# A change to a kernel

A Trainium2 kernel in Tile for eight cores. Each change is traced through the code before it is run; then its result is given, and at the end why.

## The inputs

From the reference program:

~~~python
D_MODEL = 1024
BATCH = 1
SEQ = 512
DEPTH = 2
GRID_W = 64
CTX_LEN = 256
Q_BLOCK = 128
ROPE_THETA = 10000.0
EPS = 1e-6
GQA_HEADS = 6
GQA_KV_HEADS = 2
GQA_HEAD_DIM = 64
GQA_WIDTH = GQA_HEADS * GQA_HEAD_DIM
DIFF_HEADS = 4
DIFF_QK_DIM = 32
DIFF_V_DIM = 64
DIFF_WIDTH = DIFF_HEADS * DIFF_V_DIM
MLA_HEADS = 6
MLA_NOPE = 64
MLA_ROPE = 32
MLA_V = 64
MLA_Q_RANK = 192
MLA_KV_RANK = 128
MLA_WIDTH = MLA_HEADS * MLA_V
MIX_WIDTH = GQA_WIDTH + DIFF_WIDTH + MLA_WIDTH
IN_SIZES = (
    GQA_HEADS * GQA_HEAD_DIM,
    GQA_KV_HEADS * GQA_HEAD_DIM,
    GQA_KV_HEADS * GQA_HEAD_DIM,
    2 * DIFF_HEADS * DIFF_QK_DIM,
    2 * DIFF_HEADS * DIFF_QK_DIM,
    DIFF_HEADS * DIFF_V_DIM,
    MLA_Q_RANK,
    MLA_KV_RANK,
    MLA_ROPE,
    GQA_WIDTH,
    DIFF_WIDTH,
    MLA_WIDTH,
)
IN_COLS = int(sum(IN_SIZES))
IN_SPLITS = tuple(int(s) for s in np.cumsum(IN_SIZES)[:-1])
DEEPNORM_ALPHA = (2.0 * DEPTH) ** 0.25
DEEPNORM_BETA = (8.0 * DEPTH) ** -0.25
def setup_float32(seed: int = 0) -> dict:
    key = jax.random.key(0)
    ks = jax.random.split(key, 21)
    def nrm(k, shape, s):
        return jax.random.normal(k, shape, jnp.float32) * s
    def gain(k, shape):
        return 1.0 + 0.02 * jax.random.normal(k, shape, jnp.float32)
    return {
        "x": nrm(ks[0], (BATCH, SEQ, D_MODEL), 1.0),
        "c": nrm(ks[1], (BATCH, D_MODEL), 1.0),
        "ctx": nrm(ks[2], (BATCH, CTX_LEN, D_MODEL), 1.0),
        "c_ctx": nrm(ks[3], (D_MODEL,), 1.0),
        "w_ada": nrm(ks[4], (DEPTH, D_MODEL, 3 * D_MODEL), 0.5 * D_MODEL ** -0.5),
        "b_ada": nrm(ks[5], (DEPTH, 3 * D_MODEL), 0.02),
        "w_in": nrm(ks[6], (DEPTH, D_MODEL, IN_COLS), D_MODEL ** -0.5),
        "gqa_q_g": gain(ks[7], (DEPTH, GQA_HEAD_DIM)),
        "gqa_k_g": gain(ks[8], (DEPTH, GQA_HEAD_DIM)),
        "diff_lq1": nrm(ks[9], (DEPTH, DIFF_QK_DIM), 0.1),
        "diff_lk1": nrm(ks[10], (DEPTH, DIFF_QK_DIM), 0.1),
        "diff_lq2": nrm(ks[11], (DEPTH, DIFF_QK_DIM), 0.1),
        "diff_lk2": nrm(ks[12], (DEPTH, DIFF_QK_DIM), 0.1),
        "diff_subln_g": gain(ks[13], (DEPTH, DIFF_V_DIM)),
        "mla_q_g": gain(ks[14], (DEPTH, MLA_Q_RANK)),
        "w_uq": nrm(ks[15], (DEPTH, MLA_Q_RANK, MLA_HEADS * (MLA_NOPE + MLA_ROPE)), MLA_Q_RANK ** -0.5),
        "mla_kv_g": gain(ks[16], (DEPTH, MLA_KV_RANK)),
        "w_ukv": nrm(ks[17], (DEPTH, MLA_KV_RANK, MLA_HEADS * (MLA_NOPE + MLA_V)), MLA_KV_RANK ** -0.5),
        "w_out": nrm(ks[18], (DEPTH, MIX_WIDTH, D_MODEL), DEEPNORM_BETA * MIX_WIDTH ** -0.5),
        "ln_g": gain(ks[19], (DEPTH, D_MODEL)),
        "ln_b": nrm(ks[20], (DEPTH, D_MODEL), 0.02),
    }
def setup_float32(seed=0):
    import zlib
    import numpy as np
    out = dict(_drawn_inputs(seed))
    spreads = {}
    factors = {'ctx': 6.198,
     'c_ctx': 3.474,
     'b_ada': 8.0,
     'gqa_q_g': 8.0,
     'gqa_k_g': 8.0,
     'diff_lq1': 8.0,
     'diff_lk1': 8.0,
     'diff_lq2': 8.0,
     'diff_lk2': 8.0,
     'diff_subln_g': 8.0,
     'mla_q_g': 8.0,
     'w_uq': 8.0,
     'mla_kv_g': 8.0,
     'w_ukv': 4.22}
    for name, (base, spread) in spreads.items():
        noise = np.random.default_rng([zlib.crc32(name.encode()), seed]).standard_normal(out[name].shape)
        drawn = base * np.exp(spread * noise) if base else spread * noise
        out[name] = __import__('jax').numpy.asarray(drawn.astype(out[name].dtype))
    for name, factor in factors.items():
        out[name] = (out[name] * factor).astype(out[name].dtype)
    return out
def setup_inputs():
    return {k: jnp.asarray(v).astype(jnp.bfloat16) for k, v in setup_float32(0).items()}
~~~

## The kernel

This version passes the check below. Parts that the changes do not touch are left out, as marked.

~~~python
import contextlib
import math
import numpy as np
import concourse.bass as bass
from concourse import mybir
F32 = mybir.dt.float32
BF = mybir.dt.bfloat16
FH = mybir.dt.float16
ALU = mybir.AluOpType
AF = mybir.ActivationFunctionType
AX = mybir.AxisListType
CORES = ("core_a", "core_b", "hbm")
ALPHA = 4.0 ** 0.25
EPS = 1e-6
SG, SD, SM = 64 ** -0.5, 32 ** -0.5, 96 ** -0.5
NT = 96
SRC = ((0, 64), (64, 96))
ET = mybir.EngineType
def input_shard_spec():
    return {
        "x": (None, CORES, None),
        "ctx": (None, CORES, None),
        "w_ada": (None, None, CORES),
        "b_ada": (None, CORES),
    }
def _rope_tables():
    out = np.zeros((8, NT, 256), np.float32)
    for r in range(8):
        for dim, base in ((64, 0), (32, 128)):
            half = dim // 2
            fr = (np.float32(10000.0) ** (-np.arange(0, half, 2, dtype=np.float32) / np.float32(half))).astype(np.float32)
            row = np.full((64,), r, np.float32)[:, None] * fr[None]
            col = np.arange(64, dtype=np.float32)[:, None] * fr[None]
            C = np.ones((NT, dim), np.float32)
            S = np.zeros((NT, dim), np.float32)
            C[:64] = np.concatenate([np.cos(row), np.cos(row), np.cos(col), np.cos(col)], 1)
            S[:64] = np.concatenate([-np.sin(row), np.sin(row), -np.sin(col), np.sin(col)], 1)
            out[r, :, base:base + dim] = C
            out[r, :, base + dim:base + 2 * dim] = S
        out[r, :, 192:256] = out[r, :, 128:192] * np.float32(SD)
    return out
def kernel(tc, ins, outs):
    nc = tc.nc
    V, A, G, T = nc.vector, nc.scalar, nc.gpsimd, nc.tensor
    groups = [list(range(8))]
    pid = nc.sync.partition_id()
    es = contextlib.ExitStack()
    cp = es.enter_context(tc.tile_pool(name="cp", bufs=1))
    wp = es.enter_context(tc.tile_pool(name="wp", bufs=1))
    lp = es.enter_context(tc.tile_pool(name="lp", bufs=1))
    sp = es.enter_context(tc.tile_pool(name="sp", bufs=3))
    ps = es.enter_context(tc.psum_pool(name="ps", bufs=2))
    def psA(name, dt=F32):
        return ps.tile([128, 2, 512 if dt == F32 else 1024], dt, name=name, tag="A")
    def psT(name, dt=F32):
        return ps.tile([128, 512 if dt == F32 else 1024], dt, name=name, tag="T", bufs=1)
    def psH(name, dt=F32):
        return ps.tile([128, 512 if dt == F32 else 1024], dt, name=name, tag="H", bufs=1)
    def psO(name, dt=F32):
        return ps.tile([128, 512 if dt == F32 else 1024], dt, name=name, tag="O")
    def allgather(triples, stream):
        with tc.collective(replica_groups=groups, shared_outs=[t[0] for t in triples], sems=len(triples),
                           stream=stream) as cc:
            for sem, (dst, src, pat, sizes) in zip(cc.sems, triples):
                cc.remote_dma_broadcast_einops(dst, src, remote_sem=sem, repeat=pat, **({"sizes": sizes} if sizes else {}))
            for sem, (dst, _, _, _) in zip(cc.sems, triples):
                cc.wait_inc(sem, 16, acquire=[dst])
    es.enter_context(tc.manual_schedule(engines={ET.PE, ET.DVE, ET.Activation, ET.SP}))
    A.preload_act_table_set("natural_log_exp_and_others")
    identf = cp.tile([128, 128], F32, name="identf")
    idt = nc.inline_tensor(np.eye(128, dtype=np.float32), "identc")
    c16 = cp.tile([16, 128], BF, name="c16")
    xb = cp.tile([NT, 1024], BF, name="xb")
    bada = cp.tile([128, 2, 3], BF, name="bada")
    tabs = cp.tile([NT, 256], F32, name="tabs")
    tabd = nc.inline_tensor(_rope_tables(), "ropetabs")
    C64, S64, C32, S32, C32s, S32s = (tabs[:, a:b] for a, b in
                                     ((0, 64), (64, 128), (128, 160), (160, 192), (192, 224), (224, 256)))
    SMALL = (("gqa_q_g", 64), ("gqa_k_g", 64), ("mla_q_g", 192), ("mla_kv_g", 128), ("diff_subln_g", 64),
             ("diff_lq1", 32), ("diff_lq2", 32), ("diff_lk1", 32), ("diff_lk2", 32))
    SOFF = {}
    off = 0
    for nm, n in SMALL:
        SOFF[nm] = (off, off + n)
        off += n
    srow = cp.tile([1, 2, 640], BF, name="srow")
    lnr = cp.tile([32, 128], BF, name="lnr")
    Wkv = wp.tile([128, 8, 1120], BF, name="Wkv")
    Wq = wp.tile([128, 8, 640], BF, name="Wq")
    Wg = wp.tile([128, 8, 1024], BF, name="Wg", tag="Wg")
    wuq = wp.tile([128, 2, 576], BF, name="wuq")
    wukv = wp.tile([128, 768], BF, name="wukv")
    wo = wp.tile([128, 8, 1024], BF, name="wo")
    win = [ins["w_in"][i].rearrange("(k p) c -> p k c", p=128) for i in range(2)]
    dma = nc.sync.dma_start
    def load_wada(i):
        w = wp.tile([128, 8, 384], BF, name=f"wada{i}", tag="wada")
        dma(out=w[:], in_=ins["w_ada"][i].rearrange("(k p) c -> p k c", p=128))
        return w
    def load_kv(i, k0, k1):
        dma(out=Wkv[:, k0:k1, 0:256], in_=win[i][:, k0:k1, 384:640])
        dma(out=Wkv[:, k0:k1, 256:1120], in_=win[i][:, k0:k1, 896:1760])
    def load_q(i):
        dma(out=Wq[:, :, 384:640], in_=win[i][:, :, 640:896])
        dma(out=Wq[:, :, 0:384], in_=win[i][:, :, 0:384])
    def load_g(i, a, b):
        dma(out=Wg[:, :, a:b], in_=win[i][:, :, 1760 + a:1760 + b])
    def load_ukv(i):
        dma(out=wuq[:, 0, :], in_=ins["w_uq"][i, 0:128, :])
        dma(out=wuq[0:64, 1, :], in_=ins["w_uq"][i, 128:192, :])
        dma(out=wukv[:], in_=ins["w_ukv"][i])
    def load_o(i):
        dma(out=wo[:], in_=ins["w_out"][i].rearrange("(k p) c -> p k c", p=128))
    def pace(after_ap, *tile_aps, eng=None):
        for ap in tile_aps:
            (A.copy if eng is A else (eng or G).tensor_copy)(ap, after_ap)
    dma(out=identf[:], in_=idt[:, :])
    dma(out=c16[0:8, :], in_=ins["c"][0, :].rearrange("(k p) -> k p", p=128))
    dma(out=c16[8:16, :], in_=ins["c_ctx"][:].rearrange("(k p) -> k p", p=128))
    dma(out=xb[0:64, :], in_=ins["x"][0])
    dma(out=xb[64:96, :], in_=ins["ctx"][0])
    wadas = [load_wada(0), None]
    dma(out=bada[:], in_=ins["b_ada"][:, :].rearrange("l (t p) -> p l t", p=128))
    load_kv(0, 0, 3)
    dma(out=tabs[:], in_=tabd[bass.ds(pid, 1)].rearrange("a t c -> (a t) c"))
    for j, nm in enumerate(("ln_g", "ln_b")):
        dma(out=lnr[j * 16:j * 16 + 16, :], in_=ins[nm][:, :].rearrange("l (k p) -> (l k) p", p=128))
    onesd = cp.tile([128, 128], FH, name="onesd")
    G.memset(onesd[:], 1.0 / 256)
    ones1 = cp.tile([1, NT], BF, name="ones1")
    G.memset(ones1[:], 1.0)
    onet = cp.tile([128, 1], F32, name="onet")
    G.memset(onet[:], 1.0)
    epst = cp.tile([128, 1], F32, name="epst")
    G.memset(epst[:], EPS)
    QG = cp.tile([128, 6 * NT], FH, name="QG")
    V.memset(QG[:], 0.0)
    QD = cp.tile([128, 8 * NT], FH, name="QD")
    mqTa = cp.tile([128, 2 * NT], FH, name="mqTa")
    mqTb = cp.tile([128, 2 * NT], FH, name="mqTb")
    QP = cp.tile([128, 6 * NT], FH, name="QP")
    KPE = cp.tile([128, 8, NT], FH, name="KPE")
    V.memset(mqTb[:], 0.0)
    V.memset(QP[:], 0.0)
    V.memset(KPE[96:128], 0.0)
    V.memset(wuq[64:128, 1, :], 0.0)
    V.memset(QD[:], 0.0)
    for nm, n in SMALL:
        a, b = SOFF[nm]
        nc.gpsimd.dma_start(out=srow[:, :, a:b], in_=ins[nm][:, :].rearrange("l n -> (l n)").rearrange("(o l n) -> o l n", o=1, l=2))
    identb = cp.tile([128, 128], BF, name="identb")
    V.tensor_copy(identb[:], identf[:])
    identh = cp.tile([128, 128], FH, name="identh")
    V.tensor_copy(identh[:], identf[:])
    wrm = cp.tile([128, 512], BF, name="wrm")
    V.memset(wrm[:], 0.0)
    def warm(n, bank=None):
        pw = (bank or psO)("pw")
        pw = pw[:, 0, :] if bank is psA else pw
        for _ in range(n):
            T.matmul(pw[:, 0:512], wrm[:, 0:128], wrm[:], start=True, stop=True)
    def split(src, hi, lo, eng=None):
        A.copy(hi, src)
        (eng or V).tensor_tensor(lo, src, hi, ALU.subtract)
    def rsqrt_act(out, in_, scale, p):
        A.activation(out, in_, AF.Ln, scale=scale, bias=epst[0:p, :])
        A.activation(out, out, AF.Exp, scale=-0.5)
    def sigmoid_act(out, in_, p):
        A.activation(out, in_, AF.Exp, scale=-1.0)
        A.activation(out, out, AF.Ln, bias=onet[0:p, :])
        A.activation(out, out, AF.Exp, scale=-1.0)
    pc = psT("pc", BF)
    T.transpose(pc[:, 0:16], c16[:], identb[0:16, 0:16])
    cf = cp.tile([128, 16], F32, name="cf")
    sigmoid_act(cf[:], pc[:, 0:16], 128)
    V.tensor_tensor(cf[:], cf[:], pc[:, 0:16], ALU.mult)
    csp = cp.tile([128, 2, 16], FH, name="csp")
    split(cf[:], csp[:, 0, :], csp[:, 1, :])
    cview = csp[:].rearrange("p h (s k) -> p k h s", s=2)
    mmine = [cp.tile([128, 3, 2], F32, name=f"mmine{i}") for i in range(2)]
    hold0 = {}
    def mod_mm(i):
        hold0[i] = pm = psH(f"pm{i}")
        for t in range(3):
            o = pm[:, t * 4:t * 4 + 4]
            for k in range(8):
                T.matmul(o, wadas[i][:, k, t * 128:(t + 1) * 128], cview[:, k], start=(k == 0), stop=(k == 7))
    def mod_ev(i):
        pmv = hold0[i][:, 0:12].rearrange("p (t h s) -> p t h s", h=2, s=2)
        msum = cp.tile([128, 3, 2], F32, name=f"msum{i}")
        V.tensor_tensor(msum[:], pmv[:, :, 0, :], bada[:, i, :].unsqueeze(2).to_broadcast([128, 3, 2]), ALU.add)
        V.tensor_tensor(mmine[i][:], pmv[:, :, 1, :], msum[:], ALU.add)
    def mod_gather(i):
        mall = cp.tile([128, 8, 6], F32, name=f"mall{i}")
        allgather([(mall[:], mmine[i][:].rearrange("p t s -> p (t s)"), "R p f -> S p R f", None)], f"m{i}")
        return mall
    def mod_views(i, mall):
        mall1 = cp.tile([128, 8, 6], F32, name=f"mallp{i}")
        V.tensor_scalar(mall1[:], mall[:], 1.0, None, ALU.add)
        v0, v1 = (t[:].rearrange("p r (t s) -> p s (r t)", s=2) for t in (mall, mall1))
        return (lambda a, b, s: v0[:, s, a:b], lambda a, b, s: v1[:, s, 8 + a:8 + b], lambda a, b, s: v0[:, s, 16 + a:16 + b])
    U = cp.tile([128, 8, NT], F32, name="U")
    Uh = cp.tile([128, 8, 2, NT], FH, name="Uh")
    def ln_mm(pst, k, n):
        T.matmul(pst[:, 0:2 * n], onesd[:], Uh[:, k, :, 0:n], start=(k == 0), stop=(k == 7))
    def ln_finish(pst, n):
        mu = sp.tile([128, NT], F32, name="mu", bufs=2)
        A.mul(mu[:, 0:n], pst[:, 0:n], 0.25)
        mu2 = sp.tile([128, NT], F32, name="mu2", bufs=2)
        V.tensor_tensor(mu2[:, 0:n], mu[:, 0:n], mu[:, 0:n], ALU.mult)
        va = sp.tile([128, NT], F32, name="va", bufs=2)
        V.scalar_tensor_tensor(va[:, 0:n], pst[:, n:2 * n], 4.0, mu2[:, 0:n], ALU.mult, ALU.subtract)
        V.tensor_scalar(va[:, 0:n], va[:, 0:n], 0.0, None, ALU.max)
        rs = sp.tile([128, NT], F32, name="rs", bufs=2)
        rsqrt_act(rs[:, 0:n], va[:, 0:n], 1.0, 128)
        return mu[:, 0:n], rs[:, 0:n]
    st = cp.tile([NT, 2, 6], F32, name="lnst")
    for c in range(2):
        V.bn_stats(st[:, c, :], xb[:, c * 512:(c + 1) * 512])
    mv = cp.tile([NT, 2], F32, name="lnmv")
    V.bn_aggr(mv[:], st[:].rearrange("p a b -> p (a b)"))
    rs0 = cp.tile([NT, 1], F32, name="rs0")
    rsqrt_act(rs0[:], mv[:, 1:2], 1.0, NT)
    xh = lp.tile([NT, 1024], F32, name="xh", tag="U2")
# ... lines 225 to 231 left out
    mod_ev(0)
    malls = [mod_gather(0), None]
    nrm = cp.tile([128, 8, NT], F32, name="nrm")
    pace(malls[0][0:1, 0, 0:1], Wkv[0:1, 3, 0:1])
# ... lines 236 to 240 left out
    def tables_mm(li, pcs):
        T.matmul(pcs[0:NT, 0:512], ones1[:], srow[:, li, 0:512], start=True, stop=True)
        return pcs
    def tables_mm2(li, pcl):
        T.matmul(pcl[0:NT, 0:128], ones1[:], srow[:, li, 512:640], start=True, stop=True)
        return pcl
    def make_tables(li, pcs):
        lam_init = 0.8 - 0.6 * math.exp(-0.3 * li)
        for nm, n in (("gCq", 64), ("gSq", 64), ("gCk", 64), ("gSk", 64), ("mqg", 192), ("kvg", 128), ("sub_g", 64)):
            tb[nm] = lp.tile([NT, n], F32, name=nm)
# ... lines 251 to 259 left out
    def make_tablesA(li, pcs):
        lam_init = 0.8 - 0.6 * math.exp(-0.3 * li)
        a, b = SOFF["mla_kv_g"]
        A.copy(tb["kvg"][:], pcs[0:NT, a:b])
        a, b = SOFF["mla_q_g"]
        A.mul(tb["mqg"][:], pcs[0:NT, a:b], SM)
        a, b = SOFF["diff_subln_g"]
        A.mul(tb["sub_g"][:], pcs[0:NT, a:b], 1.0 - lam_init)
    def make_tables2(li, pcl):
        lam_init = 0.8 - 0.6 * math.exp(-0.3 * li)
        tb["nlam"] = lp.tile([NT, 1], F32, name="nlam")
        lkv = sp.tile([NT, 64], F32, name="lkv", bufs=1)
        V.tensor_copy(lkv[:], pcl[0:NT, 64:128])
        lpr = sp.tile([NT, 2, 32], F32, name="lpr", bufs=1)
        V.tensor_tensor(lpr[:].rearrange("p a n -> p (a n)"), pcl[0:NT, 0:64], lkv[:], ALU.mult)
        ls = sp.tile([NT, 2], F32, name="ls")
        V.tensor_reduce(ls[:], lpr[:], AX.X, ALU.add)
        le = sp.tile([NT, 2], F32, name="le")
        A.activation(le[:], ls[:], AF.Exp)
        V.tensor_tensor(tb["nlam"][:], le[:, 1:2], le[:, 0:1], ALU.subtract)
        V.tensor_scalar(tb["nlam"][:], tb["nlam"][:], -lam_init, None, ALU.add)
    mods = [mod_views(0, malls[0]), None]
    hh_ = cp.tile([128, 8, NT], FH, name="hhi")
    hl_ = cp.tile([128, 8, NT], FH, name="hlo")
    hf = cp.tile([128, 8, NT], F32, name="hf")
    def make_h(md, src, c0, c1, ctx_eng):
        sh, sc, _ = md
        n = c1 - c0
        for s, (ta, tb_) in enumerate(SRC):
            e = ctx_eng if s else V
            w_ = tb_ - ta
            o = hf[:, c0:c1, ta:tb_]
            e.tensor_tensor(o, src[:, :, ta:tb_], sc(c0, c1, s).unsqueeze(2).to_broadcast([128, n, w_]), ALU.mult)
            e.tensor_tensor(o, o, sh(c0, c1, s).unsqueeze(2).to_broadcast([128, n, w_]), ALU.add)
        A.copy(hh_[:, c0:c1, :], hf[:, c0:c1, :])
        G.tensor_tensor(hl_[:, c0:c1, :], hf[:, c0:c1, :], hh_[:, c0:c1, :], ALU.subtract)
    lnT = cp.tile([128, 32], F32, name="lnT")
    ax = cp.tile([128, 8, NT], F32, name="ax")
    def rope(dst, z, Ct, St, H, D, n):
        q = D // 4
        t1 = sp.tile([NT, 384], F32, name="rt1", bufs=2)
        t2 = sp.tile([NT, 384], F32, name="rt2", bufs=2)
        v1 = t1[0:n, 0:H * D].rearrange("p (h d) -> p h d", d=D)
        V.tensor_tensor(v1, z.rearrange("p (h d) -> p h d", d=D), Ct[0:n].unsqueeze(1).to_broadcast([n, H, D]), ALU.mult)
        t2v = t2[0:n, 0:H * D].rearrange("p (h f a q) -> p a h f q", h=H, f=2, a=2)
        zv = z.rearrange("p (h f a q) -> p a h f q", h=H, f=2, a=2)
        Sv = St[0:n].rearrange("p (f a q) -> p a f q", f=2, a=2)
        for ab in range(2):
            V.tensor_tensor(t2v[:, ab], zv[:, 1 - ab], Sv[:, ab].unsqueeze(1).to_broadcast([n, H, 2, q]), ALU.mult)
        V.tensor_tensor(dst, t1[0:n, 0:H * D], t2[0:n, 0:H * D], ALU.add)
    def ssq(z, H, D, acc, n):
        junk = sp.tile([NT, 192], F32, name="junk", bufs=2)
        for h in range(H):
            A.activation(junk[0:n, 0:D], z[:, h * D:(h + 1) * D], AF.Square, accum_out=acc[:, h:h + 1])
    uqn = cp.tile([128, 2, 384], BF, name="uqn")
    wuk = cp.tile([128, 384], BF, name="wuk")
    hold = {}
    def weight_prep():
        G.tensor_copy(uqn[:].rearrange("p c (h d) -> p c h d", d=64),
                      wuq[:].rearrange("p c (h d) -> p c h d", d=96)[:, :, :, 0:64])
        pwk = psH("pwk", BF)
        for b in range(2):
            for j in range(3):
                T.transpose(pwk[b * 64:b * 64 + 64, j * 128:(j + 1) * 128],
                            wukv[:].rearrange("p (h d) -> p h d", d=128)[:, 2 * j + b, 0:64], identb[:])
        hold["pwk"] = pwk
    def weight_ev():
        A.copy(wuk[:], hold["pwk"][:, 0:384])
    for li in range(2):
# ... lines 329 to 345 left out
        def kv_mm(zt, c0, c1, k, stop):
            T.matmul(zt[:, 0:c1 - c0], hh_[:, k, :], Wkv[:, k, c0:c1], start=(k == 0), stop=stop)
# ... lines 348 to 360 left out
        mineA = lp.tile([NT, 384], FH, name="mineA")
        mineB = lp.tile([NT, nv], FH, name=f"mineB{li}", tag="mineB")
        KS = lp.tile([NT, 5, 128], FH, name="KS")
        KP = lp.tile([NT, 96], FH, name="KP")
        gk = lp.tile([NT, 128], F32, name="gk")
        kvn = lp.tile([NT, 128], F32, name="kvn")
        kpe = lp.tile([NT, 32], F32, name="kpe")
        mqn = lp.tile([NT, 192], F32, name="mqn")
        mqs = lp.tile([NT, 2, 192], FH, name="mqs")
        kss = sp.tile([NT, 4], F32, name="kss")
        krs = sp.tile([NT, 4], F32, name="krs")
        mKA = lp.tile([128, 5 * NT], FH, name="mKA")
        mKP = lp.tile([96, NT], FH, name="mKP")
        KA = lp.tile([128, 8, 3 * NT], FH, name="KA")
        KM = lp.tile([128, 8, 2 * NT], FH, name="KM")
        Vt = lp.tile([128, 6, 384], FH, name="Vt")
        Vm = lp.tile([128, 6, nv], FH, name=f"Vm{li}", tag="Vm")
        QS3 = lp.tile([NT, 256], FH, name="QS3")
        zqs = lp.tile([NT, 384], F32, name="zqs")
# ... lines 380 to 392 left out
        A.copy(mKA[:, 0:3 * NT], ptA[:, 0:3 * NT])
        allgather([(KA[:], mKA[:, 0:3 * NT], "R p f -> S p R f", None),
                   (Vt[:], mineA[:], "R (k t) c -> S (R t) k c", {"k": 6})], f"ka{li}")
        zq = psH("pzq")[0:nq, :]
# ... lines 397 to 428 left out
        def q0_pe():
            hold["pt4"] = pt4 = psT("pt4", FH)
            for j in range(2):
                T.transpose(pt4[:, j * nq:(j + 1) * nq], mqs[0:nq, j, 0:128], identh[0:nq, 0:nq])
            for j in range(2):
                T.transpose(pt4[0:64, (2 + j) * nq:(3 + j) * nq], mqs[0:nq, j, 128:192], identh[0:nq, 0:nq])
        def q0_ev():
            pt4 = hold["pt4"]
            V.tensor_copy(mqTa[:, 0:2 * nq], pt4[:, 0:2 * nq])
            V.tensor_copy(mqTb[0:64, 0:2 * nq], pt4[0:64, 2 * nq:4 * nq])
        def kb_pe():
            hold["ptB"] = ptB = psT("ptB", FH)
            for s in range(2):
                T.transpose(ptB[:, s * NT:(s + 1) * NT], KS[:, 3 + s, :], identh[0:NT, 0:NT])
            T.transpose(ptB[0:96, 2 * NT:3 * NT], KP[:], identh[0:NT, 0:NT])
        def kb_A():
            ptB = hold["ptB"]
            A.copy(mKA[:, 3 * NT:5 * NT], ptB[:, 0:2 * NT])
            A.copy(mKP[:], ptB[0:96, 2 * NT:3 * NT])
            allgather([(KM[:], mKA[:, 3 * NT:5 * NT], "R p f -> S p R f", None),
                       (KPE[0:96], mKP[:], "R p f -> S p R f", None),
                       (Vm[:], mineB[:], "R (k t) c -> S (R t) k c", {"k": 6})], f"km{li}")
        KAv = KA[:].rearrange("p r (s t) -> p r s t", t=NT)
        KMv = KM[:].rearrange("p r (s t) -> p r s t", t=NT)
        gq = lp.tile([NT, 384], F32, name="gq")
        gqt = lp.tile([NT, 384], F32, name="gqt")
        gqs = lp.tile([NT, 384], F32, name="gqs")
        qrs = sp.tile([NT, 6], F32, name="qrs")
        def gqa_pre():
            n = nq
            z = zqs[0:n]
            G.tensor_tensor(gqs[0:n], z, z, ALU.mult)
            g3 = gq[0:n].rearrange("p (h d) -> p h d", d=64)
            G.tensor_tensor(g3, z.rearrange("p (h d) -> p h d", d=64), tb["gCq"][0:n].unsqueeze(1).to_broadcast([n, 6, 64]), ALU.mult)
            t2v = gqt[0:n].rearrange("p (h f a q) -> p a h f q", h=6, f=2, a=2)
            zv = z.rearrange("p (h f a q) -> p a h f q", h=6, f=2, a=2)
            Sv = tb["gSq"][0:n].rearrange("p (f a q) -> p a f q", f=2, a=2)
            for ab in range(2):
                G.tensor_tensor(t2v[:, ab], zv[:, 1 - ab], Sv[:, ab].unsqueeze(1).to_broadcast([n, 6, 2, 16]), ALU.mult)
            G.tensor_tensor(gq[0:n], gq[0:n], gqt[0:n], ALU.add)
        def gqa_pre2():
            qss = sp.tile([NT, 6], F32, name="qss")
            V.tensor_reduce(qss[0:nq], gqs[0:nq].rearrange("p (h d) -> p h d", d=64), AX.X, ALU.add)
            hold["qss"] = qss
        def gqa_rs_A():
            rsqrt_act(qrs[0:nq], hold["qss"][0:nq], 1.0 / 64, nq)
        QS1 = lp.tile([NT, 3, 2, 64], FH, name="QS1")
        def gqa_a():
            G.tensor_tensor(QS1[0:nq].rearrange("p j a d -> p a j d"), gq[0:nq].rearrange("p (a j d) -> p a j d", a=2, d=64),
                            qrs[0:nq].rearrange("p (a j) -> p a j", a=2).unsqueeze(3).to_broadcast([nq, 2, 3, 64]), ALU.mult)
        def gqa_b_pe():
            hold["pt1"] = pt1 = psH("pt1", FH)
            for j in range(3):
                T.transpose(pt1[:, j * nq:(j + 1) * nq], QS1[0:nq, j].rearrange("p a d -> p (a d)"), identh[0:nq, 0:nq])
        def gqa_b_V():
            p1v = hold["pt1"][:, 0:3 * nq].rearrange("p (j t) -> p j t", t=nq)
            for a in range(2):
                r = slice(64 * a, 64 * a + 64)
                V.tensor_copy(QG[r, a * 192:a * 192 + 192].rearrange("p (j t) -> p j t", t=64), p1v[r, :, 0:64])
                if L1:
                    V.tensor_copy(
                        QG[r, 384 + a * 96:384 + a * 96 + 96].rearrange("p (j t) -> p j t", t=32), p1v[r, :, 64:96])
        QS4 = lp.tile([NT, 6, 96], FH, name="QS4")
        qnh = lp.tile([128, 3 * NT], FH, name="qnh")
        qnl = lp.tile([128, 3 * NT], FH, name="qnl")
        QAh = lp.tile([128, 6 * NT], FH, name="QAh")
        QAl = lp.tile([128, 6 * NT], FH, name="QAl")
        def mla_a_pe():
            uqv = wuq[:].rearrange("p c (h d) -> p c h d", d=96)
            hold["ppe"] = ppe = psO("ppe")
            hold["pnt"] = pnt = psO("pnt")
            for j in range(3):
                for n_, (c, l) in enumerate(mq_t):
                    T.matmul(pnt[:, j * nq:(j + 1) * nq], uqn[:, c, j * 128:(j + 1) * 128], l, start=(n_ == 0), stop=(n_ == 3))
            for n_, (c, l) in enumerate(mq_t):
                T.matmul(ppe[0:nq, 0:192], l, uqv[:, c, :, 64:96], start=(n_ == 0), stop=(n_ == 3))
        def mla_a_A():
            A.copy(qnh[:, 0:3 * nq], hold["pnt"][:, 0:3 * nq])
        def mla_a_V():
            V.tensor_tensor(qnl[:, 0:3 * nq], hold["pnt"][:, 0:3 * nq], qnh[:, 0:3 * nq], ALU.subtract)
        def mla_b_pe():
            hold["pq"] = pq = [psH("pqa0"), psO("pqa1")]
            for b in range(2):
                for j in range(3):
                    for n_, q in enumerate((qnh, qnl)):
                        T.matmul(pq[b][:, j * nq:(j + 1) * nq], wuk[b * 64:b * 64 + 64, j * 128:(j + 1) * 128],
                                 q[b * 64:b * 64 + 64, j * nq:(j + 1) * nq], start=(n_ == 0), stop=(n_ == 1))
        def mla_b_parts(a):
            v = hold["pq"][a][:, 0:3 * nq].rearrange("p (h t) -> p h t", t=nq)
            yield v[:, :, 0:64], *(q[:, a * 192:a * 192 + 192].rearrange("p (j t) -> p j t", t=64) for q in (QAh, QAl))
            if L1:
                yield v[:, :, 64:96], *(q[:, 384 + a * 96:384 + a * 96 + 96].rearrange("p (j t) -> p j t", t=32) for q in (QAh, QAl))
        def mla_b_A(a):
            for src, hi, lo in mla_b_parts(a):
                A.copy(hi, src)
        def mla_b_V(a):
            for src, hi, lo in mla_b_parts(a):
                V.tensor_tensor(lo, src, hi, ALU.subtract)
        def mla_c_ev():
            qpe = lp.tile([NT, 192], F32, name="qpe")
            rope(qpe[0:nq], hold["ppe"][0:nq, 0:192], C32, S32, 6, 32, nq)
            q3 = qpe[0:nq].rearrange("p (h d) -> p h d", d=32)
            V.tensor_copy(QS4[0:nq, :, 0:32], q3)
            G.tensor_tensor(QS4[0:nq, :, 64:96], q3, QS4[0:nq, :, 0:32], ALU.subtract)
            G.tensor_copy(QS4[0:nq, :, 32:64], QS4[0:nq, :, 0:32])
        def mla_d_pe():
            hold["pt5"] = pt5 = psH("pt5", FH)
            for h in range(6):
                p = h // 2 + 3 * (h % 2)
                T.transpose(pt5[0:96, p * nq:(p + 1) * nq], QS4[0:nq, h, :], identh[0:nq, 0:nq])
        def mla_d_A():
            p5v = hold["pt5"][0:96, 0:6 * nq].rearrange("p (h t) -> p h t", t=nq)
            A.copy(QP[0:96, 0:384].rearrange("p (h t) -> p h t", t=64), p5v[:, :, 0:64])
            if L1:
                A.copy(QP[0:96, 384:576].rearrange("p (h t) -> p h t", t=32), p5v[:, :, 64:96])
        GT = lp.tile([128, 2, 3 * NT], F32, name="GT")
        GB = lp.tile([NT, 256], F32, name="GB")
        def gate_T(j, *jjs):
            if 0 in jjs:
                hold[f"pg{j}"] = psH(f"pg{j}")
            pg = hold[f"pg{j}"]
            for jj in jjs:
                c0 = jj * 128 + (640 if j else 0)
                o = pg[:, jj * nq:(jj + 1) * nq]
                hs = (hh_, hl_) if (L1 and j) else (hh_,)
                for k in range(8):
                    for n_, h in enumerate(hs):
                        T.matmul(o, Wg[:, k, c0:c0 + 128], h[:, k, 0:nq], start=(k == 0 and n_ == 0),
                                 stop=(k == 7 and n_ == len(hs) - 1))
        def gate_T_A(j):
            pg = hold[f"pg{j}"]
            hold["gte", j] = gte = sp.tile([128, 3 * NT], F32, name="gte", bufs=2)
            sigmoid_act(gte[:, 0:3 * nq], pg[:, 0:3 * nq], 128)
        def gate_T_V(j):
            pg, gte = hold[f"pg{j}"], hold["gte", j]
            V.tensor_tensor(GT[:, j, 0:3 * nq], gte[:, 0:3 * nq], pg[:, 0:3 * nq], ALU.mult)
        def gate_B():
            pgb = psO("pgb")
            for k in range(8):
                T.matmul(pgb[0:nq, 0:256], hh_[:, k, 0:nq], Wg[:, k, 384:640], start=(k == 0), stop=(k == 7))
            hold["pgb"] = pgb
        def gate_B_A():
            hold["gbe"] = gbe = lp.tile([NT, 256], F32, name="gbe")
            sigmoid_act(gbe[0:nq], hold["pgb"][0:nq, 0:256], nq)
        def gate_B_V():
            pgb, gbe = hold["pgb"], hold["gbe"]
            V.tensor_tensor(GB[0:nq], gbe[0:nq], pgb[0:nq, 0:256], ALU.mult)
            GB3 = GB[0:nq].rearrange("p (h d) -> p h d", d=64)
            G.tensor_tensor(GB3, GB3, tb["sub_g"][0:nq].unsqueeze(1).to_broadcast([nq, 4, 64]), ALU.mult)
        def residual_prep():
            if L1:
                ptx = psH("ptx", BF)
                for k in range(8):
                    T.transpose(ptx[:, k * NT:(k + 1) * NT], xb[:, k * 128:(k + 1) * 128], identb[0:NT, 0:NT])
                hold["ptx"] = ptx
        def residual_ev():
            if L1:
                A.mul(ax[:], hold["ptx"][:, 0:8 * NT].rearrange("p (k t) -> p k t", t=NT), ALPHA)
        def lnT_pe():
            hold["pln"] = pln = psH("pln", BF)
            T.transpose(pln[:, 0:32], lnr[:], identb[0:32, 0:32])
        def lnT_ev():
            A.copy(lnT[:], hold["pln"][:, 0:32])
        def next_mods():
            if L1:
                malls[1] = mod_gather(1)
        hhT = lp.tile([128, 8, NT], FH, name="hhT")
        hlT = lp.tile([128, 3, NT], FH, name="hlT")
        def keyord(kv, k0, k1):
            return kv.rearrange("p r (k t) -> p k r t", t=16)[:, k0:k1]
        def stage1(t):
            n, ctx = t["n"], t["ctx"]
            S = psA("S")
# ... lines 602 to 613 left out
        def stage1m(t):
            n, Sv, nk, ax = t["n"], t["S"], t["nk"], t["ax"]
            mx = sp.tile([128, 1], F32, name="mx", bufs=4)
            V.tensor_reduce(mx[0:n], Sv, ax, ALU.max, negate=True)
            t["mx"] = mx
        def stage1e(t):
            n, Sv, nk, mx = t["n"], t["S"], t["nk"], t["mx"]
            P = sp.tile([128, 768], FH, name="P", bufs=3)
            l = sp.tile([128, 1], F32, name="l", bufs=4)
            Pd = P[0:n, 0:nk]
            if nk == 768:
                Pd = Pd.rearrange("p (a k) -> p a k", a=2)
            A.activation(Pd, Sv, AF.Exp, bias=mx[0:n], accum_out=l[0:n])
            t["P"], t["l"] = P, l
        def stage1b(t):
# ... lines 629 to 637 left out
            rl = sp.tile([128, 1], F32, name="rl", bufs=4)
            V.reciprocal(rl[0:n], l[0:n])
            Pn = sp.tile([128, 768], FH, name="Pn", bufs=3)
            V.tensor_scalar(Pn[0:n, 0:nk], P[0:n, 0:nk], rl[0:n], None, ALU.mult)
            t["Pn"] = Pn[0:n, 0:nk].rearrange("p (k f) -> p k f", f=128)
        def stage2(t):
            n, nb, Pn = t["n"], t["nb"], t["Pn"]
            pt = psT("ppt", FH)
            for kt in range(nb):
                T.transpose(pt[:, kt * n:(kt + 1) * n], Pn[:, kt], identh[0:n, 0:n])
            t["pt"] = pt
        def stage2e(t):
            n, nb, pt = t["n"], t["nb"], t["pt"]
            PT = sp.tile([128, 768], FH, name="PT", bufs=3)
            (V.tensor_copy if t["dve"] else A.copy)(PT[:, 0:nb * n], pt[:, 0:nb * n])
            t["PT"] = PT[:, 0:nb * n].rearrange("p (k q) -> p k q", q=n)
        def stage3(t):
            t["pv"](t["PT"], 4 if t["ctx"] else 0)
            if t.get("post"):
                t["post"]()
        def qcols(h0, nh, ctx):
            return (slice(None), slice(384 + h0 * 32, 384 + (h0 + nh) * 32) if ctx else slice(h0 * 64, (h0 + nh) * 64))
        acc = {}
        def og_bank():
            if "og" not in acc:
                acc["og"] = psO("og")
                acc["olc"] = acc["og"][:, 288:480]
            return acc["og"]
# ... lines 666 to 668 left out
            def pv(PT, k0):
                og_bank()
                ogv = acc["og"][:, 0:3 * nq].rearrange("p (c t) -> p c t", t=nq)
                for a in range(nh):
                    h = h0 + a
                    b, g = (h % 2) * 64, h // 3
                    o = ogv[b:b + 64, h // 2, t0:t0 + w]
                    for kt in range(k0, 6):
                        T.matmul(o, Vt[:, kt, g * 64:g * 64 + 64], PT[:, kt - k0, a * w:(a + 1) * w],
                                 start=(kt == k0), stop=(kt == 5))
            return dict(n=nh * w, ctx=ctx, passes=[(QG[qcols(h0, nh, ctx)], KAv[:, :, 0, :])], pv=pv)
        def gqa_post():
            og = acc["og"]
            V.tensor_tensor(hhT[:, 0:3, 0:nq], og[:, 0:3 * nq].rearrange("p (c t) -> p c t", t=nq),
                            GT[:, 0, 0:3 * nq].rearrange("p (c t) -> p c t", t=nq), ALU.mult)
        RL = lp.tile([NT, 2, 4], F32, name="RL")
        def diff_tile(j, ctx):
            w = 32 if ctx else 64
            t0 = 64 if ctx else 0
            if ctx:
                lhs, slot, hs = QD[:, 512 + j * 128:640 + j * 128], 1 + j, range(4 * j, 4 * j + 4)
            else:
                lhs, slot, hs = QD[:, j * 128:(j + 1) * 128], 1 + j // 2, range(2 * j, 2 * j + 2)
            def pv(PT, k0):
                if "od" not in acc:
                    acc["od"] = psO("od")
                for a, hh in enumerate(hs):
                    hd, s = hh // 2, hh % 2
                    o = acc["od"][t0:t0 + w, s * 256 + hd * 64:s * 256 + hd * 64 + 64]
                    for kt in range(k0, 6):
                        T.matmul(o, PT[:, kt - k0, a * w:(a + 1) * w], Vt[:, kt, 128 + hd * 64:192 + hd * 64],
                                 start=(kt == k0), stop=(kt == 5))
            return dict(n=128, ctx=ctx, passes=[(lhs, KAv[:, :, slot, :])], pv=pv,
                        rl=[RL[t0:t0 + w, hh % 2, hh // 2:hh // 2 + 1] for hh in hs])
        def diff_post():
            od = acc["od"]
            V.tensor_scalar(RL[0:nq, 1, :], RL[0:nq, 1, :], tb["nlam"][0:nq], None, ALU.mult)
            dd = lp.tile([NT, 2, 256], F32, name="dd")
            V.tensor_tensor(dd[0:nq].rearrange("p s (h d) -> p s h d", d=64), od[0:nq, 0:512].rearrange("p (s h d) -> p s h d", s=2, d=64),
                            RL[0:nq].unsqueeze(3).to_broadcast([nq, 2, 4, 64]), ALU.mult)
            do = lp.tile([NT, 256], F32, name="do")
            G.tensor_tensor(do[0:nq], dd[0:nq, 0, :], dd[0:nq, 1, :], ALU.add)
            dq2 = lp.tile([NT, 256], F32, name="dq2")
            G.tensor_tensor(dq2[0:nq], do[0:nq], do[0:nq], ALU.mult)
            acc["do"], acc["dq2"] = do, dq2
        def diff_norm():
            dss = sp.tile([NT, 4], F32, name="dss")
            V.tensor_reduce(dss[0:nq], acc["dq2"][0:nq].rearrange("p (h d) -> p h d", d=64), AX.X, ALU.add)
            acc["dss"] = dss
            do = acc["do"]
            G.tensor_tensor(do[0:nq], do[0:nq], GB[0:nq], ALU.mult)
        def diff_rs_A():
            acc["drs"] = drs = sp.tile([NT, 4], F32, name="drs")
            rsqrt_act(drs[0:nq], acc["dss"][0:nq], 1.0 / 64, nq)
        def diff_gate():
            do, drs = acc["do"], acc["drs"]
            dsp = lp.tile([NT, 256], FH, name="dsp")
            G.tensor_tensor(dsp[0:nq].rearrange("p (h d) -> p h d", d=64), do[0:nq].rearrange("p (h d) -> p h d", d=64),
                            drs[0:nq].unsqueeze(2).to_broadcast([nq, 4, 64]), ALU.mult)
            acc["dsp"] = dsp
        def diff_fin():
            pt6 = psH("pt6", FH)
            for c in range(2):
                T.transpose(pt6[:, c * nq:(c + 1) * nq], acc["dsp"][0:nq, c * 128:(c + 1) * 128], identh[0:nq, 0:nq])
            hold["pt6"] = pt6
        def diff_fin_A():
            pt6 = hold["pt6"]
            A.copy(hhT[:, 3:5, 0:nq], pt6[:, 0:2 * nq].rearrange("p (c t) -> p c t", t=nq))
        OLh = lp.tile([128, 6, NT], FH, name="OLh")
        OLl = lp.tile([128, 6, NT], FH, name="OLl")
# ... lines 739 to 743 left out
            def pv(PT, k0):
                key = "olc" if ctx else "oll"
                if ctx:
                    og_bank()
                elif key not in acc:
                    acc[key] = psO(key)
                o = acc[key][:, h0 * w:(h0 + nh) * w]
                for kt in range(k0, 6):
                    for hl in range(nhl):
                        T.matmul(o, Vm[:, kt, hl * 128:128 + hl * 128], PT[:, kt - k0, :],
                                 start=(kt == k0 and hl == 0), stop=(kt == 5 and hl == nhl - 1))
            return dict(n=nh * w, ctx=ctx, pv=pv,
                        passes=[(QAh[c], KMv[:, :, 0, :]), (QAh[c], KMv[:, :, 1, :]), (QAl[c], KMv[:, :, 0, :]),
                                (QP[c], KPE[:])])
        def mla_o(ctx):
            w = 32 if ctx else 64
            t0 = 64 if ctx else 0
            v = acc["olc" if ctx else "oll"][:, 0:6 * w].rearrange("p (h t) -> p h t", t=w)
            return v, OLh[:, :, t0:t0 + w], OLl[:, :, t0:t0 + w]
        def mla_o_A(ctx):
            v, hi, lo = mla_o(ctx)
            A.copy(hi, v)
        def mla_o_V(ctx):
            v, hi, lo = mla_o(ctx)
            V.tensor_tensor(lo, v, hi, ALU.subtract)
        def mla_fin():
            hold["om"] = om = psH("om")
            qs = (OLh, OLl)[0:nhl]
            for h in (0, 2, 4, 1, 3, 5):
                b = (h % 2) * 64
                o = om[b:b + 64, (h // 2) * nq:(h // 2 + 1) * nq]
                for n_, q in enumerate(qs):
                    T.matmul(o, ukvv[:, h, 64:128], q[:, h // 2 + 3 * (h % 2), 0:nq], start=(n_ == 0), stop=(n_ == nhl - 1))
        def mla_fin_ev():
            omv = hold["om"][:, 0:3 * nq].rearrange("p (c t) -> p c t", t=nq)
            gv = GT[:, 1, 0:3 * nq].rearrange("p (c t) -> p c t", t=nq)
            if L1:
                hold["tm"] = tm = lp.tile([128, 3, NT], F32, name="tm")
                V.tensor_tensor(tm[:], omv, gv, ALU.mult)
            else:
                V.tensor_tensor(hhT[:, 5:8, 0:nq], omv, gv, ALU.mult)
        def mla_fin_A():
            A.copy(hhT[:, 5:8, :], hold["tm"][:])
        def mla_fin_V():
            V.tensor_tensor(hlT[:], hold["tm"][:], hhT[:, 5:8, :], ALU.subtract)
        dl = [diff_tile(j, False) for j in range(4)]
        ml = [mla_tile(h0, 2, False) for h0 in (0, 2, 4)]
        gl = [gqa_tile(h0, 2, False) for h0 in (0, 2, 4)]
        dc = [diff_tile(j, True) for j in range(2)] if L1 else []
        mc = [mla_tile(0, 4, True), mla_tile(4, 2, True)] if L1 else []
        gc_ = [gqa_tile(0, 4, True), gqa_tile(4, 2, True)] if L1 else []
        if L1:
            tiles = dl[0:3] + dc[0:1] + dl[3:4] + dc[1:2] + ml[0:1] + gl[0:1] + ml[1:2] + mc[0:1] + ml[2:3]
            tiles += mc[1:2] + gc_[0:1] + gl[1:2] + gc_[1:2] + gl[2:3]
        else:
            tiles = dl + ml + gl
        (dl + dc)[-1]["post"] = diff_post
        gl[-1]["post"] = gqa_post
        def on(f, *a):
            return lambda: f(*a)
        def more_loads():
            pace(QP[0:1, 0:1], Wg[0:1, 0, 0:1], eng=V)
            load_g(0, 0, 384)
            wadas[1] = load_wada(1)
            load_o(0)
            load_kv(1, 0, 8)
            load_q(1)
        def out_mm(ks, lows, first, last):
            terms = [(k, hhT[:, k, 0:nq]) for k in ks] + [(k, hlT[:, k - 5, :]) for k in lows]
            for c in range(8):
                if first and c % 4 == 0:
                    T.matmul(acc["py"][:, c // 4, 0:4 * nq], wrm[:, 0:128], wrm[:, 0:4 * nq], start=True, stop=False)
                for n_, (k, h) in enumerate(terms):
                    T.matmul(acc["py"][:, c // 4, (c % 4) * nq:(c % 4 + 1) * nq], wo[:, k, c * 128:(c + 1) * 128], h,
                             start=False, stop=(last and c % 4 == 3 and n_ == len(terms) - 1))
        def pre_out():
            acc["py"] = psA("py")
            out_mm((3, 4), (), True, False)
        mids, pes, evAs, evVs, evBs = {}, {}, {}, {}, {}
        if L1:
            mids.update({0: [q0_pe]})
            pes.update({0: [weight_prep, mla_a_pe, gqa_pre], 1: [mla_b_pe, kb_pe], 2: [residual_prep], 3: [mla_d_pe], 4: [gate_B, lnT_pe],
                        5: [gqa_b_pe], 6: [on(gate_T, 1, 0)], 7: [on(gate_T, 1, 1)], 8: [on(gate_T, 1, 2)], 10: [on(mod_mm, 1)],
                        12: [diff_fin], 13: [on(gate_T, 0, 0, 1)], 14: [on(gate_T, 0, 2)], 15: [pre_out], 16: [mla_fin]})
            evAs.update({1: [mla_a_A, weight_ev], 2: [on(mla_b_A, 0), on(mla_b_A, 1), kb_A], 4: [mla_d_A, gqa_rs_A], 11: [diff_rs_A],
                         14: [on(mla_o_A, False)], 15: [on(mla_o_A, True)], 18: [mla_fin_A]})
            evBs.update({3: [residual_ev], 5: [lnT_ev, gate_B_A], 9: [on(gate_T_A, 1)], 13: [diff_fin_A], 15: [on(gate_T_A, 0)]})
            evVs.update({0: [q0_ev], 1: [mla_a_V, mla_c_ev], 2: [on(mla_b_V, 0)], 3: [on(mla_b_V, 1), gqa_pre2],
                         4: [gqa_a, more_loads], 6: [gqa_b_V, gate_B_V], 10: [on(gate_T_V, 1), diff_norm],
                         11: [on(mod_ev, 1), next_mods, diff_gate], 14: [on(mla_o_V, False)],
                         15: [on(mla_o_V, True)], 16: [on(gate_T_V, 0), on(load_g, 1, 0, 1024)], 17: [mla_fin_ev], 18: [mla_fin_V]})
        else:
            mids.update({0: [q0_pe]})
            pes.update({0: [weight_prep, mla_a_pe, gqa_pre, kb_pe], 1: [mla_b_pe], 2: [mla_d_pe], 3: [gqa_b_pe, gate_B],
                        5: [on(gate_T, 1, 0, 1, 2)], 7: [on(gate_T, 0, 0, 1, 2)], 9: [diff_fin], 10: [mla_fin, pre_out]})
            evAs.update({1: [mla_a_A, weight_ev, kb_A], 2: [on(mla_b_A, 0), on(mla_b_A, 1)], 3: [mla_d_A, gqa_rs_A], 8: [diff_rs_A],
                         10: [on(mla_o_A, False)]})
            evBs.update({4: [gate_B_A], 6: [on(gate_T_A, 1)], 8: [on(gate_T_A, 0)], 10: [diff_fin_A]})
            evVs.update({0: [q0_ev], 1: [mla_a_V, mla_c_ev], 2: [on(mla_b_V, 0), on(mla_b_V, 1), gqa_pre2], 3: [gqa_a],
                         4: [gqa_b_V], 5: [gate_B_V], 7: [diff_norm, on(gate_T_V, 1)], 8: [diff_gate], 9: [on(gate_T_V, 0)], 11: [mla_fin_ev]})
        for i, t in enumerate(tiles):
            t["dve"] = i % 2 == 1
        nt_ = len(tiles)
        def run(d, i):
            for f in d.get(i, []):
                f()
        run(mids, -1)
        for i in range(nt_ + 3):
            if i < nt_:
                stage1(tiles[i])
                stage1m(tiles[i])
            run(mids, i)
            if 0 <= i - 2 < nt_:
                stage2(tiles[i - 2])
                stage2e(tiles[i - 2])
            run(pes, i - 1)
            run(evAs, i)
            if 0 <= i - 1 < nt_:
                stage1b(tiles[i - 1])
            run(evVs, i)
            if i < nt_:
                stage1e(tiles[i])
            run(evBs, i)
            if 0 <= i - 3 < nt_:
                stage3(tiles[i - 3])
        gts = md[2]
        lng = lambda k: lnT[:, li * 8 + k:li * 8 + k + 1]
        lnb = lambda k: lnT[:, li * 8 + 16 + k:li * 8 + 17 + k]
        pst = psT("pst")
        out_mm((5, 6, 7), (5, 6, 7) if L1 else (), False, False)
        out_mm((0, 1, 2), (), False, True)
        for b in range(2):
            c4 = slice(4 * b, 4 * b + 4)
            pyb = acc["py"][:, b, 0:4 * nq].rearrange("p (c t) -> p c t", t=nq)
            for s, (ta, tb_) in enumerate(SRC[0:2 if L1 else 1]):
                V.tensor_tensor(U[:, c4, ta:tb_], pyb[:, :, ta:tb_], gts(4 * b, 4 * b + 4, s).unsqueeze(2).to_broadcast([128, 4, tb_ - ta]), ALU.mult)
            for c in (4 * b, 4 * b + 2):
                c2 = slice(c, c + 2)
                V.tensor_tensor(U[:, c2, 0:nq], U[:, c2, 0:nq], ax[:, c2, 0:nq], ALU.add)
                A.activation(Uh[:, c2, 1, 0:nq], U[:, c2, 0:nq], AF.Square, scale=0.25)
                for k in (c, c + 1):
                    (G.tensor_copy if k % 2 else A.copy)(Uh[:, k, 0, 0:nq], U[:, k, 0:nq])
                for k in (c, c + 1):
                    ln_mm(pst, k, nq)
        if L1:
            load_ukv(1)
            load_o(1)
            mods[1] = mod_views(1, malls[1])
        mu, rs = ln_finish(pst, nq)
        if L1:
            pct2 = psA("pct")
            pct, pct2 = tables_mm(1, pct2[:, 0, :]), tables_mm2(1, pct2[:, 1, :])
        def bc(ap, n):
            return ap.unsqueeze(1).to_broadcast([128, n, nq])
        if L1:
            pst2 = psH("pst2")
            x1 = lp.tile([128, 8, NT], F32, name="x1", tag="U2")
            for c in (0, 4):
                n4 = nrm[:, c:c + 4, :]
                V.tensor_tensor(n4, U[:, c:c + 4, :], bc(mu, 4), ALU.subtract)
                V.tensor_tensor(n4, n4, bc(rs, 4), ALU.mult)
            for k in range(4):
                A.activation(x1[:, k, :], nrm[:, k, :], AF.Identity, scale=lng(k), bias=lnb(k))
            gb_, bb_ = (lnT[:, li * 8 + o + 4:li * 8 + o + 8].unsqueeze(2).to_broadcast([128, 4, NT]) for o in (0, 16))
            V.tensor_tensor(nrm[:, 4:8, :], nrm[:, 4:8, :], gb_, ALU.mult)
            V.tensor_tensor(x1[:, 4:8, :], nrm[:, 4:8, :], bb_, ALU.add)
            for c in (0, 2):
                G.tensor_copy(Uh[:, c:c + 2, 0, :], x1[:, c:c + 2, :])
                A.activation(Uh[:, c:c + 2, 1, :], x1[:, c:c + 2, :], AF.Square, scale=0.25)
            V.scalar_tensor_tensor(Uh[:, 4:8, 1, :], x1[:, 4:8, :], 0.0625, x1[:, 4:8, :], ALU.mult, ALU.mult)
            for c in (4, 6):
                A.copy(Uh[:, c:c + 2, 0, :], x1[:, c:c + 2, :])
            for k in range(8):
                ln_mm(pst2, k, NT)
            warm(8)
            mu, rs = ln_finish(pst2, NT)
            for a, b in ((0, 2), (2, 5), (5, 8)):
                n2 = nrm[:, a:b, :]
                V.tensor_tensor(n2, x1[:, a:b, :], bc(mu, b - a), ALU.subtract)
                V.tensor_tensor(n2, n2, bc(rs, b - a), ALU.mult)
                make_h(mods[1], n2, a, b, G)
            G.tensor_scalar(ax[:, :, 0:64], x1[:, :, 0:64], ALPHA, None, ALU.mult)
        else:
            xo = lp.tile([128, 8, 64], BF, name="xo")
            pto = psT("pto", BF)
            ob = lp.tile([64, 1024], BF, name="ob")
            oall = wp.tile([64, 8, 1024], BF, name="oall", tag="Wg")
            for c in (0, 4):
                n3 = nrm[:, c:c + 4, 0:64]
                V.tensor_tensor(n3, U[:, c:c + 4, 0:64], bc(mu, 4), ALU.subtract)
                V.tensor_tensor(n3, n3, bc(rs, 4), ALU.mult)
                if c == 0:
                    for k in range(4):
                        A.activation(xo[:, k, :], nrm[:, k, 0:64], AF.Identity, scale=lng(k), bias=lnb(k))
                else:
                    gb_, bb_ = (lnT[:, li * 8 + o + c:li * 8 + o + c + 4].unsqueeze(2).to_broadcast([128, 4, 64]) for o in (0, 16))
                    V.tensor_tensor(n3, n3, gb_, ALU.mult)
                    V.tensor_tensor(xo[:, c:c + 4, :], n3, bb_, ALU.add)
                for k in range(c, c + 4):
                    T.transpose(pto[0:64, k * 128:(k + 1) * 128], xo[:, k, :], identb[:])
                hs = slice(c * 128, c * 128 + 512)
                (V.tensor_copy if c else A.copy)(ob[:, hs], pto[0:64, hs])
            halves = [slice(0, 512), slice(512, 1024)]
            allgather([(oall[:, :, hs], ob[:, hs], "R p f -> S p R f", None) for hs in halves], "o")
            for hs in halves:
                nc.sync.dma_start(out=outs[0][0].rearrange("(r p) f -> p r f", p=64)[:, :, hs], in_=oall[:, :, hs])
    es.close()
~~~

## The check

Each version is built for the chip and then run in the instruction-level simulator with its race detector on. The run must end, and the outputs must be finite and agree with the reference within bounds. A version can fail by a data race, a semaphore race, a deadlock, NaN or inf, wrong values, a read of memory that it has not written, or a refusal by the build. The simulator fills memory that was never written with NaN and refuses most reads of bytes that still belong to an earlier tile. Tile gives a tile its slot at its first write; tiles of one tag take their slots in the order in which the code first writes them, while other ready work may be reordered; a deadlock over slots is found when the kernel is built. The race detector takes semaphore waits and drains, with what follows from them, as order. Queue order serves between TensorE's matmuls and transposes, except in the row-tile case below; on another engine it does not order a compute instruction's write after an earlier compute instruction's read, whatever the distance. It also counts as data races, when nothing orders them, two engines on one PSUM bank and 32-partition quadrant, reads included; two matmuls from different row tiles of one tiling mode into one bank and quadrant; and two Pool instructions in which different Q7 cores both read or both write the same 16 partitions, the cores being counted from each operand's start partition. A wait on an engine's compute instruction covers its earlier compute instructions. Most reads of SBUF or PSUM bytes last written under another tensor's name are refused, padding included.

## Change 1, to the kernel above

~~~diff
--- before.py
+++ after.py
@@ -3,6 +3,8 @@
 import numpy as np
 import concourse.bass as bass
 from concourse import mybir
+from concourse.libnrt import PhysicalAddress
+from concourse.replica_groups import get_dma_mask_from_physical, logical_to_physical_core_id
 F32 = mybir.dt.float32
 BF = mybir.dt.bfloat16
 FH = mybir.dt.float16
@@ -944,7 +946,21 @@
                 hs = slice(c * 128, c * 128 + 512)
                 (V.tensor_copy if c else A.copy)(ob[:, hs], pto[0:64, hs])
             halves = [slice(0, 512), slice(512, 1024)]
-            allgather([(oall[:, :, hs], ob[:, hs], "R p f -> S p R f", None) for hs in halves], "o")
+            with tc.collective(replica_groups=groups, shared_outs=[oall[:]], sems=2, stream="o") as cc:
+                for arm in tc.SwitchCoreId([ET.Pool], n=512):
+                    rank = arm.logical % 8
+                    phys = [logical_to_physical_core_id(arm.logical - rank + r, arm.node_id_4) for r in range(8)]
+                    if rank:
+                        dst = PhysicalAddress.from_phys(phys[0])
+                        for sem, hs in zip(cc.sems, halves):
+                            cc.remote_dma(oall[:, rank, hs], ob[:, hs], remote_sem=sem, pid=dst.pnc, routing_id=dst.rid,
+                                          dma_engine_mask=get_dma_mask_from_physical(phys[rank], phys[0]))
+                    else:
+                        cc.wait_entry_barrier(synchronizes=[oall[:]])
+                        inc = sum(bin(get_dma_mask_from_physical(phys[r], phys[0])).count("1") for r in range(1, 8))
+                        for sem, hs in zip(cc.sems, halves):
+                            cc.wait_inc(sem, inc, acquire=[oall[:, :, hs]])
+            nc.sync.dma_start(out=outs[0][0, 0:64, :], in_=ob[:])
             for hs in halves:
-                nc.sync.dma_start(out=outs[0][0].rearrange("(r p) f -> p r f", p=64)[:, :, hs], in_=oall[:, :, hs])
+                nc.sync.dma_start(out=outs[0][0, 64:512, :].rearrange("(r p) f -> p r f", p=64)[:, :, hs], in_=oall[:, 1:8, hs])
     es.close()
~~~

### Trace

1. The diff, hunk by hunk.
 - Imports: `PhysicalAddress`, `get_dma_mask_from_physical`, `logical_to_physical_core_id`. No buffer is touched.
 - The `allgather(..., "o")` of two halves becomes a `tc.collective` on the same stream with `shared_outs=[oall[:]]` and two semaphores. Inside is a per-core switch on Pool: ranks 1 to 7 send, rank 0 waits.
 - A new store `outs[0][0, 0:64, :]` from `ob`.
 - The two half stores now cover output rows 64 to 511 and read `oall[:, 1:8, hs]`, slots 1 to 7. They stand outside the switch.

2. Which layer runs this code? The block is in the `else` of `if L1`. An earlier `if L1` branch calls `mod_views(1, ...)` and `load_ukv(1)`, so `L1` is the first layer and the changed branch is the second. There `nq` is 64, since `xo` is `[128, 8, 64]` and `ob` is `[64, 1024]`.

3. Shapes of the sends. `oall` is `[64, 8, 1024]` BF. For rank 1, half 0, the destination is `oall[:, 1, 0:512]` and the source is `ob[:, 0:512]`, both `[64, 512]`. For rank 4, half 1, it is `oall[:, 4, 512:1024]` from `ob[:, 512:1024]`. Rank 7 fills slot 7. The 14 sends land on seven disjoint slots of one core's SBUF. Every operand is in SBUF, which a DMA may reach, and dim 0 is the partition. No two writes overlap, so the suspicion of colliding remote writes closes on the index `rank`.

4. Who is the target? `dst = PhysicalAddress.from_phys(phys[0])` is fixed, for every rank from 1 to 7. With `groups = [list(range(8))]`, logical cores 0 to 7 give `rank` 0 to 7 and base `arm.logical - rank` 0. So every send ends at rank 0. The old call used the pattern `"R p f -> S p R f"` with a broadcast, which filled all eight slots on every core.

5. Semaphore counts. Does rank 0's wait match what arrives? It waits for `inc`, the sum over r = 1 to 7 of the bits of `get_dma_mask_from_physical(phys[r], phys[0])`. The senders pass the same call with the same arguments as `dma_engine_mask`, where `phys[rank]` is their own entry. If each engine in the mask adds one, the sum is exactly the full arrival count. The Trainium skill's DMA page says that each participating engine's last descriptor is a strongly ordered +1 that lands after that engine's data, and that only the full count means all data landed. How the increments of a masked remote DMA are made up is not printed. The passing code's 16 is for eight broadcasting senders, two per sender, so a different total here is no contradiction. Each half has its own semaphore, so increments of one half cannot satisfy the other's wait. No mismatch is shown by the printed lines.

6. Could a send arrive at rank 0 while Wg is still being read there? `oall` has `tag="Wg"` in `wp`, which has `bufs=1`, so it takes the bytes of the gate weights. `shared_outs=[oall[:]]` declares the target, and rank 0 has `cc.wait_entry_barrier(synchronizes=[oall[:]])`. Whether `remote_dma` itself waits for rank 0's ready signal is inside the builder and is not visible. The last gate reads are the `gate_T(0, ...)` and `gate_T(1, ...)` matmuls of the second layer, well before this point. No failure is established here.

7. The reads after the collective on rank 0. `oall[:, 1:8, 0:512]` is `[64, 7, 512]`; the destination `outs[0][0, 64:512, :]` has 448 rows, rearranged with p=64 to r=7, then `[64, 7, 512]`. Shapes agree. Slots 1 to 7 were all written by the senders, and `acquire=[oall[:, :, hs]]` holds the store until they land. Slot 0 is never written, and it is never read. Rows 0 to 63 come from `ob`, which `A.copy` (half 0) and `V.tensor_copy` (half 1) wrote; the dependency is a plain tile one. The three stores cover disjoint rows or columns, so rank 0 closes cleanly.

8. The same reads on rank 1. The stores are at the level of `with`, after it ends, not under `if rank` or its `else`; every core issues them. On rank 1, who writes `oall[:, 1:8, 0:512]` in rank 1's own SBUF? Its own arm names `oall[:, rank, hs]`, but with `pid=dst.pnc` and `routing_id=dst.rid`, so those bytes go to rank 0. Ranks 2 to 7 also send to rank 0. Rank 0 sends nothing. No engine on rank 1 writes `oall` locally; only the removed broadcast did. So the writer set is empty on ranks 1 to 7.

9. What is in those bytes? `oall` takes 8 × 1024 × 2 = 16384 bytes per partition on partitions 0 to 63. `Wg` is `[128, 8, 1024]` BF, 16384 bytes per partition, on all 128. With one slot under the tag, `oall` covers exactly Wg's bytes. The last local writer is `load_g(1, 0, 1024)`, run in the first layer's schedule at index 16, under the name Wg. Thus rank 1's store would read slots 1 to 7 of bytes last written as another tile. The check refuses such a read. For the middle rank 4 and the last rank 7 the result is identical.

10. Could `shared_outs` alone make these bytes `oall`'s? It declares an output for scheduling and slot assignment; it moves no data. The check speaks of bytes last written under another tensor's name, and no line writes them on ranks 1 to 7. The suspicion stays open toward failure.

11. Remaining places. On ranks 1 to 7 the store of `ob` into rows 0 to 63 puts that core's own tokens where rank 0's belong, so those cores' outputs would be wrong if compared. This is met only after the stores. Sends and the new store both only read `ob`, so no conflict there. The waits of the removed block return only on rank 0; the other cores' stores have no arrival to wait for, consistent with step 8. No PSUM or pool space changes.

12. Weighing. Rank 0 looks right: its riskiest access, the store of slots 1 to 7, is closed by `cc.wait_inc(sem, inc, acquire=...)`. The certain fault is the unguarded store on seven other cores from an `oall` that nobody wrote there, over stale Wg bytes. Wrong output on those cores ranks second, a builder objection or hang in the unseen collective code third. The forecast is a refused read of another tile's data.

Verdict before the run: it reads memory that it has not written, or goes out of bounds (chance of passing: 14 in 100).

### Result

The version read memory that it had not written, or went out of bounds.

~~~text
concourse.bass_interp.WorkerFailure: Worker process crashed during simulation: 2 (exit code 1), 3 (exit code 1), 6 (exit code 1), 7 (exit code 1)
Worker 2 raised RuntimeError: Attempt to read data for sbuf tensor oall_2315 (id: 352) accessed memory that's potentially conflicting with
- Wg_123 (line 92, id: 15)
(The other workers' errors are in this exception's `raised`, and on stderr.)
~~~

## Why change 1 failed

Another version passed the same check. Against the failing version:

~~~diff
--- before.py
+++ after.py
@@ -947,7 +947,7 @@
                 (V.tensor_copy if c else A.copy)(ob[:, hs], pto[0:64, hs])
             halves = [slice(0, 512), slice(512, 1024)]
             with tc.collective(replica_groups=groups, shared_outs=[oall[:]], sems=2, stream="o") as cc:
-                for arm in tc.SwitchCoreId([ET.Pool], n=512):
+                for arm in tc.SwitchCoreId([ET.Pool, ET.SP], n=512):
                     rank = arm.logical % 8
                     phys = [logical_to_physical_core_id(arm.logical - rank + r, arm.node_id_4) for r in range(8)]
                     if rank:
@@ -960,7 +960,7 @@
                         inc = sum(bin(get_dma_mask_from_physical(phys[r], phys[0])).count("1") for r in range(1, 8))
                         for sem, hs in zip(cc.sems, halves):
                             cc.wait_inc(sem, inc, acquire=[oall[:, :, hs]])
-            nc.sync.dma_start(out=outs[0][0, 0:64, :], in_=ob[:])
-            for hs in halves:
-                nc.sync.dma_start(out=outs[0][0, 64:512, :].rearrange("(r p) f -> p r f", p=64)[:, :, hs], in_=oall[:, 1:8, hs])
+                        nc.sync.dma_start(out=outs[0][0, 0:64, :], in_=ob[:])
+                        for hs in halves:
+                            nc.sync.dma_start(out=outs[0][0, 64:512, :].rearrange("(r p) f -> p r f", p=64)[:, :, hs], in_=oall[:, 1:8, hs])
     es.close()
~~~

The message names `oall_2315` conflicting with `Wg_123`. `oall` carries `tag="Wg"` in `wp`, which has `bufs=1`, so it takes the slot last filled by `load_g(1, 0, 1024)`.

In the failing version each rank from 1 to 7 sends its `ob` with `pid=dst.pnc, routing_id=dst.rid`, where `dst` comes from `phys[0]`. Only rank 0's `oall` is filled. The loop reading `in_=oall[:, 1:8, hs]` stands after the switch, so every core runs it. On ranks 1 to 7 no line writes those slots, and the read meets gate weights. A wait cannot help: the join pads the other arms up to rank 0's count, but padding brings no data. The old broadcast filled `oall` on all eight cores, which protected these stores.

The repair moves the three stores into rank 0's `else` arm, and `ET.SP` joins the switch because `nc.sync` issues them. This is a cure: the other ranks no longer read `oall`.

The deciding rule, that most reads of bytes last written under another name are refused, this store's among them, comes from the check and the message. On a chip ranks 1 to 7 would store stale weights into rows 64 to 511 of `outs`; whether anything uses those cores' `outs` is not printed, and it was not run.

The trace in hindsight. The forecast was right. Step 8 decided it: the stores run on every core while all sends go to rank 0; step 9 named the stale tile.

Step 9's "covers exactly Wg's bytes" is false: `oall` has 64 partitions, `Wg` has 128, so it covers half of them.

Step 11's "the other cores' stores have no arrival to wait for" is false for the two half stores: the join pads the other arms, so those two stores, which read `oall`, do wait for the count, without data. Its "waits of the removed block" stand in the added block. Step 12's "unguarded store" holds only in the sense that no rank arm encloses the store.

Step 11's second fault, `ob` stored on every core, is absent from the passing version, whose stores sit in rank 0's arm. The pass settles in the simulator the doubts of steps 5 and 6 on mask counts and entry order. The message lists workers 2, 3, 6 and 7 only; why not all seven ranks is not printed.

To carry over. When a broadcast to all cores becomes a gather to one, check that every later read of the gathered tile sits in that core's arm, unless the other cores write those bytes themselves under that name: no send lands there, and where the tag had an earlier tile the slot can still hold it.
